# A change to a kernel

A Trainium2 kernel in Tile. Each change is traced through the code before it is run; then its result is given, and at the end why.

## The reference

~~~python
import math
import jax, jax.numpy as jnp
from jax import lax
import numpy as np
D_MODEL = 1024
BATCH = 1
SEQ = 512
DEPTH = 1
DEC_BATCH = 1
DEC_SEQ = 1024
PAST_LEN = 128
MIX_WIDTH = D_MODEL
HEAD_DIM = 64
N_HEADS = 8
N_KV = 2
GROUP = N_HEADS // N_KV
ATTN_WIDTH = N_HEADS * HEAD_DIM
CONV_CH = MIX_WIDTH - ATTN_WIDTH
CONV_K = 31
WINDOW = 128
BLOCK = 128
N_BUCKETS = 32
MAX_DISTANCE = 128
D_FF = 2816
FFN_CONV_K = 3
PROJ_WIDTH = ATTN_WIDTH + 2 * N_KV * HEAD_DIM + 2 * CONV_CH
EPS = 1e-6
NEG = -1e30
kernel_name = "hybrid_bidir_window_gqa_conformer_convffn"
def _rmsnorm(x, g):
    x32 = x.astype(jnp.float32)
    y = x32 * lax.rsqrt(jnp.mean(x32 * x32, axis=-1, keepdims=True) + EPS)
    return (y * g.astype(jnp.float32)).astype(x.dtype)
def _layernorm(x, g, b):
    x32 = x.astype(jnp.float32)
    mu = jnp.mean(x32, axis=-1, keepdims=True)
    xc = x32 - mu
    y = xc * lax.rsqrt(jnp.mean(xc * xc, axis=-1, keepdims=True) + EPS)
    return (y * g.astype(jnp.float32) + b.astype(jnp.float32)).astype(x.dtype)
def _dwconv(x, w, b):
    k = w.shape[0]
    pad = (k - 1) // 2
    y = lax.conv_general_dilated(
        x, w[:, None, :].astype(x.dtype), window_strides=(1,), padding=[(pad, pad)],
        dimension_numbers=("NWC", "WIO", "NWC"), feature_group_count=x.shape[-1])
    return y + b.astype(x.dtype)
def _t5_buckets(rel):
    nb = N_BUCKETS // 2
    ret = (rel > 0).astype(jnp.int32) * nb
    n = jnp.abs(rel)
    max_exact = nb // 2
    nf = jnp.maximum(n, 1).astype(jnp.float32)
    large = max_exact + (jnp.log(nf / max_exact) / math.log(MAX_DISTANCE / max_exact)
                         * (nb - max_exact)).astype(jnp.int32)
    large = jnp.minimum(large, nb - 1)
    return ret + jnp.where(n < max_exact, n, large)
def _band_bias(rel_bias):
    qi = jnp.arange(BLOCK, dtype=jnp.int32)[:, None]
    kj = jnp.arange(3 * BLOCK, dtype=jnp.int32)[None, :] - BLOCK
    rel = kj - qi
    vals = rel_bias.astype(jnp.float32)[_t5_buckets(rel)]
    vals = jnp.transpose(vals, (2, 0, 1)).reshape(N_KV, GROUP, BLOCK, 3 * BLOCK)
    band = jnp.abs(rel) <= WINDOW
    return vals, band
def _band_blocks(t, nb):
    b = t.shape[0]
    tp = jnp.pad(t, ((0, 0), (BLOCK, BLOCK), (0, 0), (0, 0))).reshape(b, nb + 2, BLOCK, N_KV, HEAD_DIM)
    return jnp.concatenate([tp[:, :-2], tp[:, 1:-1], tp[:, 2:]], axis=2)
def _window_attn(q, k, v, bias, band, sink):
    b, s, _ = q.shape
    nb = s // BLOCK
    qb = q.reshape(b, nb, BLOCK, N_KV, GROUP, HEAD_DIM)
    kb = _band_blocks(k.reshape(b, s, N_KV, HEAD_DIM), nb)
    vb = _band_blocks(v.reshape(b, s, N_KV, HEAD_DIM), nb)
    kpos = jnp.arange(nb)[:, None] * BLOCK + jnp.arange(3 * BLOCK)[None, :] - BLOCK
    kvalid = (kpos >= 0) & (kpos < s)
    mask = band[None] & kvalid[:, None, :]
    sc = jnp.einsum("bnqhgd,bnkhd->bnhgqk", qb, kb,
                    preferred_element_type=jnp.float32) * (HEAD_DIM ** -0.5)
    sc = sc + bias[None, None]
    sc = jnp.where(mask[None, :, None, None], sc, NEG)
    sk = sink.astype(jnp.float32).reshape(N_KV, GROUP, 1, 1)
    m = jnp.maximum(jnp.max(sc, axis=-1, keepdims=True), sk)
    p = jnp.exp(sc - m)
    denom = jnp.sum(p, axis=-1, keepdims=True) + jnp.exp(sk - m)
    p = (p / denom).astype(v.dtype)
    o = jnp.einsum("bnhgqk,bnkhd->bnqhgd", p, vb)
    return o.reshape(b, s, ATTN_WIDTH)
def _trunk(x, bias, band, norm_attn_g, w_in, attn_sink, conv_dw_w, conv_dw_b, conv_ln_g,
           conv_ln_b, w_out, norm_ffn_g, w_up, ffn_dw_w, ffn_dw_b, w_down, norm_final_g):
    kv_w = N_KV * HEAD_DIM
    for l in range(DEPTH):
        h = _rmsnorm(x, norm_attn_g[l])
        z = h @ w_in[l]
        q = z[..., :ATTN_WIDTH]
        k = z[..., ATTN_WIDTH:ATTN_WIDTH + kv_w]
        v = z[..., ATTN_WIDTH + kv_w:ATTN_WIDTH + 2 * kv_w]
        c0 = ATTN_WIDTH + 2 * kv_w
        ca = z[..., c0:c0 + CONV_CH]
        cb = z[..., c0 + CONV_CH:]
        a_out = _window_attn(q, k, v, bias, band, attn_sink[l])
        c = ca * jax.nn.sigmoid(cb)
        c = _dwconv(c, conv_dw_w[l], conv_dw_b[l])
        c = jax.nn.silu(_layernorm(c, conv_ln_g[l], conv_ln_b[l]))
        x = x + jnp.concatenate([a_out, c], axis=-1) @ w_out[l]
        h = _rmsnorm(x, norm_ffn_g[l])
        u = _dwconv(h @ w_up[l], ffn_dw_w[l], ffn_dw_b[l])
        x = x + (jax.nn.silu(u[..., :D_FF]) * u[..., D_FF:]) @ w_down[l]
    return _rmsnorm(x, norm_final_g)
def setup_inputs(seed: int = 0) -> dict:
    key = jax.random.key(seed)
    ks = jax.random.split(key, 20)
    f32 = jnp.float32
    nrm = lambda k, shape, scale: jax.random.normal(k, shape, f32) * scale
    return {
        "x_prompt": nrm(ks[0], (BATCH, SEQ, D_MODEL), 1.0),
        "x_sample": nrm(ks[1], (DEC_BATCH, DEC_SEQ, D_MODEL), 1.0),
        "rel_bias": nrm(ks[2], (N_BUCKETS, N_HEADS), 0.5),
        "norm_attn_g": 1.0 + nrm(ks[3], (DEPTH, D_MODEL), 0.02),
        "w_in": nrm(ks[4], (DEPTH, D_MODEL, PROJ_WIDTH), D_MODEL ** -0.5),
        "attn_sink": nrm(ks[5], (DEPTH, N_HEADS), 0.5),
        "conv_dw_w": nrm(ks[6], (DEPTH, CONV_K, CONV_CH), CONV_K ** -0.5),
        "conv_dw_b": nrm(ks[7], (DEPTH, CONV_CH), 0.02),
        "conv_ln_g": 1.0 + nrm(ks[8], (DEPTH, CONV_CH), 0.02),
        "conv_ln_b": nrm(ks[9], (DEPTH, CONV_CH), 0.02),
        "w_out": nrm(ks[10], (DEPTH, MIX_WIDTH, D_MODEL), MIX_WIDTH ** -0.5),
        "norm_ffn_g": 1.0 + nrm(ks[11], (DEPTH, D_MODEL), 0.02),
        "w_up": nrm(ks[12], (DEPTH, D_MODEL, 2 * D_FF), D_MODEL ** -0.5),
        "ffn_dw_w": nrm(ks[13], (DEPTH, FFN_CONV_K, 2 * D_FF), FFN_CONV_K ** -0.5),
        "ffn_dw_b": nrm(ks[14], (DEPTH, 2 * D_FF), 0.02),
        "w_down": nrm(ks[15], (DEPTH, D_FF, D_MODEL), D_FF ** -0.5),
        "norm_final_g": 1.0 + nrm(ks[16], (D_MODEL,), 0.02),
    }
def reference(x_prompt, x_sample, rel_bias, norm_attn_g, w_in, attn_sink, conv_dw_w, conv_dw_b,
              conv_ln_g, conv_ln_b, w_out, norm_ffn_g, w_up, ffn_dw_w, ffn_dw_b, w_down,
              norm_final_g):
    bias, band = _band_bias(rel_bias)
    y_prompt = _trunk(x_prompt, bias, band, norm_attn_g, w_in, attn_sink, conv_dw_w, conv_dw_b,
                      conv_ln_g, conv_ln_b, w_out, norm_ffn_g, w_up, ffn_dw_w, ffn_dw_b, w_down,
                      norm_final_g)
    y_sample = _trunk(x_sample, bias, band, norm_attn_g, w_in, attn_sink, conv_dw_w, conv_dw_b,
                      conv_ln_g, conv_ln_b, w_out, norm_ffn_g, w_up, ffn_dw_w, ffn_dw_b, w_down,
                      norm_final_g)
    return (y_prompt, y_sample)
_drawn_inputs = setup_inputs
def setup_inputs(seed=0):
    import zlib
    import numpy as np
    out = dict(_drawn_inputs(seed))
    spreads = {}
    factors = {'norm_attn_g': 5.847,
     'attn_sink': 8.0,
     'conv_dw_b': 13.579,
     'conv_ln_g': 20.672,
     'conv_ln_b': 20.55,
     'norm_ffn_g': 10.892,
     'ffn_dw_b': 11.234,
     'norm_final_g': 23.557}
    for name, (base, spread) in spreads.items():
        noise = np.random.default_rng([zlib.crc32(name.encode()), seed]).standard_normal(out[name].shape)
        drawn = base * np.exp(spread * noise) if base else spread * noise
        out[name] = __import__('jax').numpy.asarray(drawn.astype(out[name].dtype))
    for name, factor in factors.items():
        out[name] = (out[name] * factor).astype(out[name].dtype)
    return out
~~~

## The kernel

This version passes the check below. Parts that the changes do not touch are left out, as marked.

~~~python
from collections import deque
from contextlib import ExitStack
import concourse.bass as bass
import concourse.tile as tile
from concourse import mybir
from concourse._compat import with_exitstack
from concourse.masks import make_identity
F32 = mybir.dt.float32
F32R = mybir.dt.float32r
BF16 = mybir.dt.bfloat16
AF = mybir.ActivationFunctionType
ALU = mybir.AluOpType
P = 128
D = 1024
KC = D // P
NT = 512
HD = 64
NH = 8
NKV = 2
GRP = NH // NKV
ATT = NH * HD
CCH = 512
CK = 31
PAD = CK // 2
FF = 2816
NJ = FF // P
EPS = 1e-6
NEG = -1e30
QSCALE = HD ** -0.5
COL_K = ATT
COL_V = ATT + NKV * HD
# ... lines 32 to 39 stand in the diff
        for kind, (count, size) in classes.items():
            for i in range(count):
                self.free.append((f"{kind}{i}", size))
    def tile(self, shape, dt=F32, nbytes=4):
        need = nbytes
        for s in shape:
            need *= s
        fits = [s for s in self.free if s[1] >= need]
        if not fits:
            raise RuntimeError(f"no slot for {need} bytes")
        least = min(s[1] for s in fits)
        slot = next(s for s in fits if s[1] == least)
        self.free.remove(slot)
        self.n += 1
        return Held(self, slot, self.pool.tile([P] + list(shape), dt, tag=slot[0], name=f"{slot[0]}_{self.n}", bufs=1))
class Held:
    def __init__(self, slots, slot, t):
        self.slots, self.slot, self.t = slots, slot, t
    def __getitem__(self, i):
        return self.t[i]
    def __del__(self):
        self.slots.free.append(self.slot)
@with_exitstack
def tile_hybrid_encoder(ctx: ExitStack, tc: tile.TileContext, xs, rel_bias, norm_attn_g, w_in,
                        attn_sink, conv_dw_w, conv_dw_b, conv_ln_g, conv_ln_b, w_out, norm_ffn_g,
                        w_up, ffn_dw_w, ffn_dw_b, w_down, norm_final_g, onehot, outs):
    nc = tc.nc
    cst = ctx.enter_context(tc.tile_pool(name="cst", bufs=1))
    big = ctx.enter_context(tc.tile_pool(name="big", bufs=1))
# ... lines 69 to 75 stand in the diff
        return sb.tile(shape, dt)
    def sm(n):
        return sb.tile([n])
    def bank(pool=None):
        if pool is None:
            alone[0] += 1
            pool = (pa, pb, pa)[alone[0] % 3]
        return pool.tile([NT])
    GR = [dict(g=0, nN=1, nb=4, x=xs[0], o=outs[0], T=512), dict(g=1, nN=2, nb=8, x=xs[1], o=outs[1], T=1024)]
    ident = cst.tile([P, P], F32, name="ident")
    nhalf = cst.tile([P, 1], F32, name="nhalf")
# ... lines 87 to 89 left out
    def rstd_of(ss, n, out):
        nc.gpsimd.tensor_scalar(out, ss, 1.0 / n, EPS, op0=ALU.mult, op1=ALU.add)
        nc.gpsimd.tensor_tensor(out, out, nhalf[:], op=ALU.pow)
    def load_x(G, tt):
        x = sb.tile([D])
        nc.sync.dma_start(x[:], G["x"][tt * P:(tt + 1) * P, :])
        return x
    def chunk_raw(src, col):
        raw = sb.tile([KC, P])
        nc.sync.dma_start(raw[:], src[:, col:col + P].rearrange("(k p) c -> p k c", p=P))
        return raw
    def split(raw):
        shape = list(raw.t.shape[1:])
        hi, lo = sb.tile(shape, F32R), sb.tile(shape, F32R)
        nc.scalar.copy(hi[:], raw[:])
        nc.gpsimd.tensor_tensor(lo[:], raw[:], hi[:].bitcast(F32), op=ALU.subtract)
        return hi, lo
# ... lines 107 to 109 left out
    nconv = len(order)
# ... lines 111 to 115 left out
    raws, ws = {}, {}
    def want_raw(i):
        if i < nch and i not in raws and i not in ws:
            raws[i] = chunk_raw(w_in[0], order[i][2])
    def want_w(i):
        if i < nch and i not in ws:
            want_raw(i)
            ws[i] = split(raws.pop(i))
    xq = {0: [load_x(GR[0], tt) for tt in range(4)]}
    want_raw(0)
    make_identity(nc, ident)
    def rows_T(parts, out):
        r = sb.tile([P])
        n = 0
        for src, k in parts:
            nc.scalar.dma_start(r[n:n + k, :], src)
            n += k
        pt = bank()
        nc.tensor.transpose(pt[:, :n], r[:n, :], ident[:n, :n])
        nc.vector.tensor_copy(out, pt[:, :n])
# ... lines 136 to 139 left out
    gA, gF, cvb = vecs[:, 0:8], vecs[:, 8:16], vecs[:, 16:20]
    lng, lnb, fb = vecs[:, 20:24], vecs[:, 24:28], vecs[:, 28:72]
    def norm_in_place(x, k):
        ss, rs = sm(1), sm(1)
        junk = sb.tile([D], BF16, 2)
        if k % 2 == 0:
            nc.scalar.activation(junk[:], x[:], AF.Square, accum_out=ss[:])
        else:
            nc.vector.tensor_tensor_reduce(out=junk[:], in0=x[:], in1=x[:], scale=1.0, scalar=0.0,
                                           op0=ALU.mult, op1=ALU.add, accum_out=ss[:])
        rstd_of(ss[:], D, rs[:])
        nc.vector.tensor_scalar_mul(x[:], x[:], rs[:])
    def transposed(xn, g):
        h = []
        for kc in range(KC):
            pt = bank()
            for i in range(4):
                nc.tensor.transpose(pt[:, i * P:(i + 1) * P], xn[i][:, kc * P:(kc + 1) * P], ident[:])
            hi, lo = sb.tile([NT], F32R), sb.tile([NT], F32R)
            nc.scalar.activation(hi[:], pt[:], AF.Identity, scale=g[:, kc:kc + 1])
            nc.vector.scalar_tensor_tensor(lo[:], pt[:], g[:, kc:kc + 1], hi[:].bitcast(F32),
# ... lines 161 to 184 stand in the diff
            hi, lo = h[kc]
            nc.tensor.matmul(out, whi[:, kc, :], hi[:], start=(kc == 0), stop=False)
            nc.tensor.matmul(out, whi[:, kc, :], lo[:], start=False, stop=False)
            nc.tensor.matmul(out, wlo[:, kc, :], hi[:], start=False, stop=(kc == KC - 1))
# ... lines 189 to 194 stand in the diff
    pending, later, done = deque(), deque(), set()
    def conv_items(g, c, cp):
# ... lines 197 to 203 stand in the diff
            t = off[k]
# ... lines 205 to 215 stand in the diff
        yield cost
        k = 0
        for t in range(1, CK - noff):
            nc.vector.scalar_tensor_tensor(acc, cp[:, t:t + T], w(t), acc, op0=ALU.mult, op1=ALU.add)
            if t % 2 == 1 and k < noff:
                offload(k)
                k += 1
            yield cost
# ... lines 224 to 234 stand in the diff
            try:
                budget -= next(queue[0][1])
            except StopIteration:
                done.add(queue.popleft()[0])
    tanh_t, cpads, kt, vt = {}, {}, {}, {}
    def evac(kind, c, nt, src):
        g, n = (0, 0) if nt == 0 else (1, nt - 1)
        T = GR[g]["T"]
        cols = slice(n * NT, (n + 1) * NT)
        if kind == "cb":
            t = sb.tile([NT])
            nc.scalar.activation(t[:], src, AF.Tanh, scale=0.5)
            tanh_t[nt, c] = t
        elif kind == "ca":
            if n == 0:
                cp = sb.tile([T + 2 * PAD])
                nc.gpsimd.memset(cp[:, 0:PAD], 0.0)
                nc.gpsimd.memset(cp[:, PAD + T:2 * PAD + T], 0.0)
                cpads[g, c] = cp
            cp = cpads[g, c]
            nc.vector.scalar_tensor_tensor(cp[:, PAD + n * NT:PAD + (n + 1) * NT], tanh_t.pop((nt, c))[:], 1.0, src,
                                           op0=ALU.add, op1=ALU.mult)
        elif kind == "q":
            hi, lo = sb.tile([NT], F32R), sb.tile([NT], F32R)
            nc.scalar.activation(hi[:], src, AF.Identity, scale=QSCALE)
            nc.vector.scalar_tensor_tensor(lo[:], src, QSCALE, hi[:].bitcast(F32),
                                           op0=ALU.mult, op1=ALU.subtract)
            for e in range(2):
                for L, s in ((0, hi), (1, lo)):
                    nc.sync.dma_start(
                        qsd[nt][:, L * HD:(L + 1) * HD, 2 * c + e, :].rearrange("b p t -> p b t"),
                        s[e * HD:(e + 1) * HD, :].bitcast(F32).rearrange("p (b t) -> p b t", t=P))
        elif kind == "k":
            hi, lo = sb.tile([NT], F32R), sb.tile([NT], F32R)
            nc.scalar.copy(hi[:], src)
            nc.vector.tensor_tensor(lo[:], src, hi[:].bitcast(F32), op=ALU.subtract)
            for kv in range(NKV):
                if g == 0:
                    kt[0, kv] = [sb.tile([T], F32R) for _ in range(2)]
                for L, s in ((0, hi), (1, lo)):
                    src_k = s[kv * HD:(kv + 1) * HD, :].bitcast(F32)
                    if g == 0:
                        for half in range(2):
                            nc.sync.dma_start(kt[0, kv][L][half * HD:(half + 1) * HD, :].bitcast(F32), src_k)
                    else:
                        nc.sync.dma_start(ksd[:, kv, L, cols], src_k)
        else:
            vs = sb.tile([NT])
            nc.scalar.copy(vs[:], src)
            pt = bank(None if g == 0 else pb)
            for i in range(4):
                nc.tensor.transpose(pt[:, i * P:(i + 1) * P], vs[:, i * P:(i + 1) * P], ident[:])
            vh, vl = sb.tile([NT], F32R), sb.tile([NT], F32R)
            nc.scalar.copy(vh[:], pt[:])
            nc.vector.tensor_tensor(vl[:], pt[:], vh[:].bitcast(F32), op=ALU.subtract)
            if g == 0:
                vt[0] = (vh, vl)
            else:
                for L, v in ((0, vh), (1, vl)):
                    nc.sync.dma_start(vsd[:, n, L, :], v[:].bitcast(F32))
    h1 = {}
    def make_h1(nt):
# ... lines 297 to 303 stand in the diff
        proj(pp[:], ws[i], h1[nt])
        evac(kind, c, nt, pp[:])
        if kind == "ca" and nt != 1:
            g = 0 if nt == 0 else 1
            (pending, later)[g].append(((g, c), conv_items(g, c, cpads.pop((g, c)))))
        pump(budget)
    want_raw(1)
    make_h1(0)
    want_w(0)
    xq[1] = [load_x(GR[1], i) for i in range(4)]
    want_raw(2)
    want_w(1)
# ... lines 316 to 326 left out
    sinkb = cst.tile([P, NH], F32, name="sinkb")
    nc.scalar.dma_start(sinkb[:], attn_sink[0].partition_broadcast(P))
    nsink = cst.tile([P, NH], F32, name="nsink")
    nc.vector.tensor_scalar_mul(nsink[:], sinkb[:], -1.0)
    step(0, 0, 0.0)
    make_h1(1)
    step(1, 0, 0.0)
    want_w(2)
    xq[2] = [load_x(GR[1], 4 + i) for i in range(4)]
    step(2, 0, 4.5)
    step(0, 1, 4.5)
    make_h1(2)
    step(1, 1, 4.5)
    want_raw(3)
    step(0, 2, 4.5)
    ws.pop(0)
    want_w(3)
    step(1, 2, 4.5)
    ws.pop(1)
    step(2, 1, 4.5)
    step(2, 2, 4.5)
    ws.pop(2)
    def bias_to_dram():
        oh = sb.tile([NT])
        nc.scalar.dma_start(oh[:33, :], onehot)
        rb = cst.tile([33, NH], F32, name="rb")
        nc.scalar.dma_start(rb[:32, :], rel_bias)
        nc.vector.memset(rb[32:33, :], NEG)
        pbk = bank()
        nc.tensor.matmul(pbk[:NH, :], rb[:33, :], oh[:33, :], start=True, stop=True)
        bv = sb.tile([NT])
        nc.vector.tensor_copy(bv[:NH, :], pbk[:NH, :])
        bvd = dr.tile([NH, NT], F32, name="bvd")
        nc.scalar.dma_start(bvd[:], bv[:NH, :])
        d = dr.tile([P, NH, NT], F32, name="bbd")
# ... lines 362 to 364 left out
    for i in range(3, nconv):
        want_raw(i + 1)
        for nt in range(3):
            step(i, nt, 4.6)
            if nt == 0:
                want_w(i + 1)
        ws.pop(i)
    for i in range(nconv, nconv + 6):
        want_raw(i + 1)
        step(i, 0, 4.5)
        want_w(i + 1)
        ws.pop(i)
    h1.pop(0)
    bias = []
    b0 = bbd[:]
    def load_bias():
        for h in range(NH):
            bt = sb.tile([3 * P])
            nc.scalar.dma_start(bt[:], bass.AP(b0.tensor, b0.offset + h * NT + P - 1, [[NH * NT - 1, P], [1, 3 * P]]))
            bias.append(bt)
    load_bias()
# ... lines 386 to 397 stand in the diff
    def scores(u):
# ... lines 399 to 410 stand in the diff
        for j in range(GRP):
# ... lines 412 to 418 stand in the diff
                out=p[:, :nk], in0=sc[:, :nk], in1=bias[h][:, off:off + nk], scale=1.0,
                scalar=-3.0e38, op0=ALU.add, op1=ALU.max, accum_out=mx[:, j:j + 1])
            pr.append(p)
        nc.vector.scalar_tensor_tensor(negm[:], mx[:], -1.0, nsink[:, hs], op0=ALU.mult, op1=ALU.min)
        nc.vector.tensor_tensor(es[:], sinkb[:, hs], negm[:], op=ALU.add)
        for j in range(GRP):
            nc.scalar.activation(pr[j][:, :nk], pr[j][:, :nk], AF.Exp, bias=negm[:, j:j + 1],
                                 accum_out=den[:, j:j + 1])
        nc.scalar.activation(es[:], es[:], AF.Exp)
        nc.vector.tensor_tensor(den[:], den[:], es[:], op=ALU.add)
        nc.vector.reciprocal(den[:], den[:])
# ... lines 430 to 445 stand in the diff
        for n, k in enumerate(kts):
            pt = bank(pa)
            for j in range(GRP):
                nc.tensor.transpose(pt[:, j * P:(j + 1) * P], pr[j][:, n * P:(n + 1) * P], ident[:])
            hi, lo = sb.tile([NT], F32R), sb.tile([NT], F32R)
            nc.scalar.copy(hi[:], pt[:])
            nc.vector.tensor_tensor(lo[:], pt[:], hi[:].bitcast(F32), op=ALU.subtract)
            if n == 0:
                po = bank(pa)
            cs = slice((k % 4) * P, (k % 4 + 1) * P)
            vh, vl = (v[:, cs] for v in vt[nt0 + k // 4])
            last = n == len(kts) - 1
            nc.tensor.matmul(po[:], vh, hi[:], start=(n == 0), stop=False)
            nc.tensor.matmul(po[:], vl, hi[:], start=False, stop=False)
# ... lines 460 to 471 stand in the diff
        for c in range(4):
            nc.tensor.transpose(pt[:, c * P:(c + 1) * P], cv[:, c, :], ident[:])
        st, mv, rs = sm(6), sm(2), sm(1)
        nc.vector.bn_stats(st[:], pt[:])
        nc.vector.bn_aggr(mv[:], st[:])
        rstd_of(mv[:, 1:2], 1.0, rs[:])
        xh = sb.tile([CCH])
        nc.vector.tensor_scalar(xh[:], pt[:], mv[:, 0:1], rs[:], op0=ALU.subtract, op1=ALU.mult)
        p2 = bank(pb)
        for c in range(4):
            nc.tensor.transpose(p2[:, c * P:(c + 1) * P], xh[:, c * P:(c + 1) * P], ident[:])
        y, t = sb.tile([4, P]), sb.tile([4, P])
        for c in range(4):
            nc.scalar.activation(y[:, c, :], p2[:, c * P:(c + 1) * P], AF.Identity,
# ... lines 486 to 508 stand in the diff
                x1[i] = x
            else:
                nc.sync.dma_start(x1d[b], x[:])
            ss = sm(1)
# ... lines 513 to 530 stand in the diff
            for L in range(2):
                for half in range(2):
                    nc.sync.dma_start(kt[1, kv][L][half * HD:(half + 1) * HD, :].bitcast(F32), ksd[:, kv, L, :])
        for n in range(2):
            vt[1 + n] = (sb.tile([NT], F32R), sb.tile([NT], F32R))
# ... lines 536 to 576 stand in the diff
        if k not in x1:
            x1[k] = sb.tile([D])
            nc.sync.dma_start(x1[k][:], x1d[k - 4])
    def make_h2(g, n, keep):
        ts = []
        for i in range(n * 4, n * 4 + 4):
            k = i if g == 0 else 4 + i
            a = sb.tile([D])
            if keep:
                load_x1(k)
                src = x1[k]
            else:
                src = a
# ... lines 590 to 596 stand in the diff
        if k < len(seq):
            upr[k, half] = chunk_raw(w_up[0], half * FF + seq[k][1] * P)
    def want_up(k, half):
        if k < len(seq):
            upw[k, half] = split(upr.pop((k, half)))
    def want_dn_raw(k):
        j = seq[k][1]
        dnr[k] = []
        for n in range(2):
            raw = sb.tile([NT])
            nc.sync.dma_start(raw[:], w_down[0, j * P:(j + 1) * P, n * NT:(n + 1) * NT])
            dnr[k].append(raw)
    def split_dn(k):
        return [split(r) for r in dnr.pop(k)]
    def up_half(k, half):
        G, j = seq[k]
        g, nN = G["g"], G["nN"]
        w = upw.pop((k, half))
        pu = []
        for n in range(nN):
            pu.append(bank(pa))
            proj(pu[n][:], w, h2[g, n])
        f = half * NJ + j
        w = lambda t: fw[:, t * 44 + f:t * 44 + f + 1]
        us = []
        def tap(u, c0, c1, src, t):
            nc.vector.scalar_tensor_tensor(u[:, c0:c1], src, w(t), u[:, c0:c1], op0=ALU.mult, op1=ALU.add)
        for n in range(nN):
            u = sb.tile([NT])
            nc.scalar.activation(u[:], pu[n][:], AF.Identity, scale=w(1), bias=fb[:, f:f + 1])
            tap(u, 1, NT, pu[n][:, 0:NT - 1], 0)
            if n > 0:
                tap(u, 0, 1, pu[n - 1][:, NT - 1:NT], 0)
            tap(u, 0, NT - 1, pu[n][:, 1:NT], 2)
            if n < nN - 1:
                tap(u, NT - 1, NT, pu[n + 1][:, 0:1], 2)
            us.append(u)
        return us
    def gate(ug, uv):
        gs = []
        for a, b in zip(ug, uv):
            t = sb.tile([NT])
            nc.scalar.activation(t[:], a[:], AF.Tanh, scale=0.5)
            nc.vector.scalar_tensor_tensor(t[:], t[:], 1.0, a[:], op0=ALU.add, op1=ALU.mult)
            nc.vector.tensor_tensor(t[:], t[:], b[:], op=ALU.mult)
            hi, lo = sb.tile([NT], F32R), sb.tile([NT], F32R)
            nc.scalar.copy(hi[:], t[:])
            nc.gpsimd.tensor_tensor(lo[:], t[:], hi[:].bitcast(F32), op=ALU.subtract)
            gs.append((hi, lo))
        return gs
    def down(G, parts, fin):
        base = 4 * G["g"]
        for tt in range(G["nb"]):
            acc = x1[base + tt]
            c = slice((tt % 4) * P, (tt % 4 + 1) * P)
            for n in range(2):
                pd = down_bank()
                s = slice(n * NT, (n + 1) * NT)
                for x, (gs, wd) in enumerate(parts):
                    hi, lo = gs[tt // 4]
                    wh, wl = wd[n]
                    nc.tensor.matmul(pd[:], hi[:, c], wh[:], start=(x == 0), stop=False)
                    nc.tensor.matmul(pd[:], hi[:, c], wl[:], start=False, stop=False)
                    nc.tensor.matmul(pd[:], lo[:, c], wh[:], start=False, stop=(x == len(parts) - 1))
                nc.vector.tensor_tensor(acc[:, s], pd[:], acc[:, s], op=ALU.add)
            if fin is not None:
                ss, rs = sm(1), sm(1)
                o = sb.tile([D])
                nc.scalar.activation(o[:], acc[:], AF.Square, accum_out=ss[:])
                rstd_of(ss[:], D, rs[:])
                nc.vector.scalar_tensor_tensor(o[:], acc[:], rs[:], fin[:], op0=ALU.mult, op1=ALU.mult)
                nc.sync.dma_start(G["o"][tt * P:(tt + 1) * P, :], o[:])
                x1.pop(base + tt)
    pe_, turn = [], [0]
    def down_bank():
# ... lines 672 to 693 stand in the diff
            h2.pop((G["g"], n))
        fin = sb.tile([D])
        nc.scalar.dma_start(fin[:], norm_final_g.partition_broadcast(P))
        parts = [(x, split_dn(kk)) for x, kk in prev]
        prev.clear()
        down(G, parts, fin)
    for half in range(2):
        want_up_raw(0, half)
    for half in range(2):
# ... lines 703 to 745 stand in the diff
        load_x1(k)
    for k in range(NJ, 2 * NJ):
        ffn_step(k)
    ffn_end(GR[1])
_NAMES = ["x_prompt", "x_sample", "rel_bias", "norm_attn_g", "w_in", "attn_sink", "conv_dw_w",
          "conv_dw_b", "conv_ln_g", "conv_ln_b", "w_out", "norm_ffn_g", "w_up", "ffn_dw_w",
          "ffn_dw_b", "w_down", "norm_final_g"]
def _window_onehot(np):
    oh = np.zeros((33, 512), np.float32)
    edges = (8, 12, 16, 23, 32, 46, 64, 91)
    for i in range(511):
# ... lines 757 to 784 left out
~~~

## The check

Each version is built for the chip and then run in the instruction-level simulator with its race detector on. The run must end, and the outputs must be finite and agree with the reference within bounds. A version can fail by a data race, a semaphore race, a deadlock, NaN or inf, wrong values, a read of memory that it has not written, or a refusal by the build. The simulator fills memory that was never written with NaN and refuses most reads of bytes that still belong to an earlier tile. Tile gives a tile its slot at its first write; tiles of one tag take their slots in the order in which the code first writes them, while other ready work may be reordered; a deadlock over slots is found when the kernel is built. The race detector takes semaphore waits and drains, with what follows from them, as order. Queue order serves between TensorE's matmuls and transposes, except in the row-tile case below; on another engine it does not order a compute instruction's write after an earlier compute instruction's read, whatever the distance. It also counts as data races, when nothing orders them, two engines on one PSUM bank and 32-partition quadrant, reads included; two matmuls from different row tiles of one tiling mode into one bank and quadrant; and two Pool instructions in which different Q7 cores both read or both write the same 16 partitions, the cores being counted from each operand's start partition. A wait on an engine's compute instruction covers its earlier compute instructions. Most reads of SBUF or PSUM bytes last written under another tensor's name are refused, padding included.

## Change 1, to the kernel above

~~~diff
--- before.py
+++ after.py
@@ -32,8 +32,13 @@
 COL_CA = ATT + 2 * NKV * HD
 COL_CB = COL_CA + CCH
 NOFF = (0, 8)
-UN = [0, 0, 1, 1, 1, 0, 1, 1, 1, 0, 1, 1]
-PF = 6.0
+UN = [1, 1, 1, 1, 2, 2]
+PB = 3.0
+PC = 8.0
+PF = 3.5
+U0 = 3
+WOJ = 6
+KEEP = set(range(12))
 class Slots:
     def __init__(self, pool, classes):
         self.pool, self.free, self.n = pool, [], 0
@@ -69,7 +74,7 @@
     dr = ctx.enter_context(tc.tile_pool(name="dr", bufs=1, space=bass.MemoryType.DRAM))
     ps = ctx.enter_context(tc.tile_pool(name="ps", bufs=1, space=bass.MemoryType.PSUM))
     psc_pool = tc.alloc_tile_pool(name="psc", bufs=1, space=bass.MemoryType.PSUM)
-    sb = Slots(big, dict(q=(31, 4096), c=(4, 4224), h=(29, 2048), d=(2, 2176), s=(32, 64)))
+    sb = Slots(big, dict(q=(15, 4096), c=(4, 4224), h=(61, 2048), d=(2, 2176), s=(32, 64)))
     pa, pb = Slots(ps, dict(a=(4, 2048))), Slots(ps, dict(b=(2, 2048)))
     alone = [0]
     def t4(shape, dt=F32):
@@ -161,24 +166,6 @@
                                            op0=ALU.mult, op1=ALU.subtract)
             h.append((hi, lo))
         return h
-    class Pair:
-        def __init__(self, t, n):
-            self.t, self.n = t, n
-        def __getitem__(self, i):
-            return self.t[:, self.n, :]
-    def transposed4(xn, g):
-        h = []
-        for kc in range(KC):
-            pt = bank()
-            for i in range(4):
-                nc.tensor.transpose(pt[:, i * P:(i + 1) * P], xn[i][:, kc * P:(kc + 1) * P], ident[:])
-            hl = sb.tile([2, NT], F32R)
-            hi, lo = Pair(hl, 0), Pair(hl, 1)
-            nc.scalar.activation(hi[:], pt[:], AF.Identity, scale=g[:, kc:kc + 1])
-            nc.vector.scalar_tensor_tensor(lo[:], pt[:], g[:, kc:kc + 1], hi[:].bitcast(F32),
-                                           op0=ALU.mult, op1=ALU.subtract)
-            h.append((hi, lo))
-        return h
     def proj(out, w, h):
         whi, wlo = w
         for kc in range(KC):
@@ -189,6 +176,7 @@
     qsd = [dr.tile([4, P, NH, P], F32, name=f"qsd{i}") for i in range(3)]
     vsd = dr.tile([P, 2, 2, NT], F32, name="vsd")
     ksd = dr.tile([HD, NKV, 2, 1024], F32, name="ksd")
+    catd = dr.tile([8, P, 2, 4 * P], F32, name="catd")
     cvd = [dr.tile([P, 4, G["T"]], F32, name=f"cvd{G['g']}") for G in GR]
     x1d = dr.tile([8, P, D], F32, name="x1d")
     rs2 = cst.tile([P, 12], F32, name="rs2")
@@ -197,7 +185,7 @@
         T = GR[g]["T"]
         w = lambda t: cvw[:, t * 4 + c:t * 4 + c + 1]
         cost = 0.13 + T / 960.0
-        pacc = sb.tile([T])
+        pacc = [sb.tile([NT]) for _ in range(T // NT)]
         noff = NOFF[g]
         off = list(range(CK - noff, CK))
         def offload(k):
@@ -205,11 +193,11 @@
             for n in range(T // NT):
                 a, e = n * NT, (n + 1) * NT
                 if k == 0:
-                    nc.scalar.activation(pacc[:, a:e], cp[:, t + a:t + e], AF.Identity, scale=w(t))
+                    nc.scalar.activation(pacc[n][:], cp[:, t + a:t + e], AF.Identity, scale=w(t))
                 else:
                     pr = sb.tile([NT])
                     nc.scalar.activation(pr[:], cp[:, t + a:t + e], AF.Identity, scale=w(t))
-                    nc.gpsimd.tensor_tensor(pacc[:, a:e], pacc[:, a:e], pr[:], op=ALU.add)
+                    nc.gpsimd.tensor_tensor(pacc[n][:], pacc[n][:], pr[:], op=ALU.add)
         hold = psc_pool.tile([P, 2 * NT], F32, tag="c", name=f"cv_{g}_{c}", bufs=1)
         acc = hold[:, :T]
         nc.vector.tensor_scalar(acc, cp[:, 0:T], w(0), cvb[:, c:c + 1], op0=ALU.mult, op1=ALU.add)
@@ -224,11 +212,13 @@
         while k < noff:
             offload(k)
             k += 1
-        if noff:
-            nc.vector.tensor_tensor(pacc[:], acc, pacc[:], op=ALU.add)
-        else:
-            nc.scalar.copy(pacc[:], acc)
-        nc.sync.dma_start(cvd[g][:, c, :], pacc[:])
+        for n, p in enumerate(pacc):
+            cols = slice(n * NT, (n + 1) * NT)
+            if noff:
+                nc.vector.tensor_tensor(p[:], acc[:, cols], p[:], op=ALU.add)
+            else:
+                nc.scalar.copy(p[:], acc[:, cols])
+            nc.sync.dma_start(cvd[g][:, c, cols], p[:])
         yield cost
     def pump(budget, queue=pending):
         while queue and budget > 0:
@@ -297,7 +287,7 @@
         xt = xq.pop(nt)
         for k, x in enumerate(xt):
             norm_in_place(x, k)
-        h1[nt] = (transposed if nt == 0 else transposed4)(xt, gA)
+        h1[nt] = transposed(xt, gA)
     def step(i, nt, budget):
         kind, c, col = order[i]
         pp = bank(None if i < nconv + 6 else pb)
@@ -386,12 +376,13 @@
     blocks = [(G, b) for G in GR for b in range(G["nb"])]
     NB = len(blocks)
     qt, cats, units = {}, {}, {}
-    def load_q(i):
-        if i < NB and i not in qt:
-            q = sb.tile([NH, P], F32R)
+    def load_q(u):
+        if u < 2 * NB and u not in qt:
+            q = sb.tile([GRP, P], F32R)
+            i, kv = divmod(u, 2)
             nt, b = divmod(i, 4)
-            nc.sync.dma_start(q[:].bitcast(F32), qsd[nt][b])
-            qt[i] = q
+            nc.sync.dma_start(q[:].bitcast(F32), qsd[nt][b, :, kv * GRP:(kv + 1) * GRP, :])
+            qt[u] = q
     def window(i):
         G, b = blocks[i]
         return [k for k in (b - 1, b, b + 1) if 0 <= k < G["nb"]]
@@ -399,12 +390,13 @@
         if u >= 2 * NB:
             return
         i, kv = divmod(u, 2)
-        load_q(i)
+        load_q(u)
+        load_q(u + 1)
         G, b = blocks[i]
         kts = window(i)
         k0, nk = kts[0] * P, len(kts) * P
         off = (kts[0] - b + 1) * P
-        q = qt[i]
+        q = qt.pop(u)
         mx, negm, den, es = sm(GRP), sm(GRP), sm(GRP), sm(GRP)
         hs = slice(kv * GRP, (kv + 1) * GRP)
         pr = []
@@ -412,7 +404,7 @@
             h = kv * GRP + j
             sc = bank(pa)
             for L in range(2):
-                nc.tensor.matmul(sc[:, :nk], q[:, h, :], kt[G["g"], kv][L][:, k0:k0 + nk],
+                nc.tensor.matmul(sc[:, :nk], q[:, j, :], kt[G["g"], kv][L][:, k0:k0 + nk],
                                  start=(L == 0), stop=(L == 1))
             p = sb.tile([3 * P])
             nc.vector.tensor_tensor_reduce(
@@ -430,16 +422,15 @@
         for j in range(GRP):
             nc.scalar.activation(pr[j][:, :nk], pr[j][:, :nk], AF.Identity, scale=den[:, j:j + 1])
         units[u] = pr
-        if kv == 1:
-            qt[i] = None
-    def cat_of(i):
-        if i not in cats:
-            cats[i] = (sb.tile([KC, P], F32R), sb.tile([KC, P], F32R))
-        return cats[i]
+    def cat_of(i, part):
+        if (i, part) not in cats:
+            cats[i, part] = (sb.tile([4, P], F32R), sb.tile([4, P], F32R))
+        return cats[i, part]
     def values(u):
         i, kv = divmod(u, 2)
+        G, b = blocks[i]
         kts = window(i)
-        cat = cat_of(i)
+        cat = cat_of(i, 0)
         pr = units.pop(u)
         nt0 = 0 if i < 4 else 1
         po = None
@@ -460,12 +451,20 @@
             nc.tensor.matmul(po[:], vh, lo[:], start=False, stop=last)
         rows = slice(kv * HD, (kv + 1) * HD)
         src = po[rows, :].rearrange("p (j t) -> p j t", t=P)
-        nc.scalar.copy(cat[0][rows, 0:4, :], src)
-        nc.vector.tensor_tensor(cat[1][rows, 0:4, :], src, cat[0][rows, 0:4, :].bitcast(F32),
+        nc.scalar.copy(cat[0][rows, :, :], src)
+        nc.vector.tensor_tensor(cat[1][rows, :, :], src, cat[0][rows, :, :].bitcast(F32),
                                 op=ALU.subtract)
+        if kv == 1 and G["g"] == 1:
+            cat = cats.pop((i, 0))
+            for L in range(2):
+                nc.sync.dma_start(catd[b, :, L, :].rearrange("p (j t) -> p j t", t=P), cat[L][:].bitcast(F32))
+    def load_cat(i):
+        cats[i, 0] = (sb.tile([4, P], F32R), sb.tile([4, P], F32R))
+        for L in range(2):
+            nc.sync.dma_start(cats[i, 0][L][:].bitcast(F32), catd[blocks[i][1], :, L, :].rearrange("p (j t) -> p j t", t=P))
     def conv_norm(i):
         G, b = blocks[i]
-        cat = cat_of(i)
+        cat = cat_of(i, 1)
         cv = sb.tile([4, P])
         nc.sync.dma_start(cv[:], cvd[G["g"]][:, :, b * P:(b + 1) * P])
         pt = bank(pb)
@@ -486,23 +485,22 @@
                                  scale=lng[:, c:c + 1], bias=lnb[:, c:c + 1])
         nc.scalar.activation(t[:], y[:], AF.Tanh)
         nc.vector.scalar_tensor_tensor(t[:], t[:], 1.0, y[:], op0=ALU.add, op1=ALU.mult)
-        nc.scalar.copy(cat[0][:, 4:8, :], t[:])
-        nc.vector.tensor_tensor(cat[1][:, 4:8, :], t[:], cat[0][:, 4:8, :].bitcast(F32), op=ALU.subtract)
-    xr, x1 = {}, {}
-    KEEP = {0, 1, 2, 3, 11}
+        nc.scalar.copy(cat[0][:], t[:])
+        nc.vector.tensor_tensor(cat[1][:], t[:], cat[0][:].bitcast(F32), op=ALU.subtract)
+    xr, x1, wo = {}, {}, {}
     def out_half(i, n, pool):
         G, b = blocks[i]
-        cat = cats[i]
-        if n == 0:
+        if i not in xr:
             xr[i] = load_x(G, b)
         x = xr[i]
         po = pool.tile([NT])
         s = slice(n * NT, (n + 1) * NT)
         for kc in range(KC):
-            wh, wl = (w[:, s] for w in wo[kc])
-            nc.tensor.matmul(po[:], cat[0][:, kc, :], wh, start=(kc == 0), stop=False)
-            nc.tensor.matmul(po[:], cat[0][:, kc, :], wl, start=False, stop=False)
-            nc.tensor.matmul(po[:], cat[1][:, kc, :], wh, start=False, stop=(kc == KC - 1))
+            wh, wl = wo[kc, n]
+            ch, cl = (t[:, kc % 4, :] for t in cats[i, kc // 4])
+            nc.tensor.matmul(po[:], ch, wh[:], start=(kc == 0), stop=False)
+            nc.tensor.matmul(po[:], ch, wl[:], start=False, stop=False)
+            nc.tensor.matmul(po[:], cl, wh[:], start=False, stop=(kc == KC - 1))
         nc.vector.tensor_tensor(x[:, s], po[:], x[:, s], op=ALU.add)
         if n == 1:
             if i in KEEP:
@@ -513,18 +511,18 @@
             junk = sb.tile([D], BF16, 2)
             nc.scalar.activation(junk[:], x[:], AF.Square, accum_out=ss[:])
             rstd_of(ss[:], D, rs2[:, i:i + 1])
-            cats.pop(i)
+            cats.pop((i, 0)), cats.pop((i, 1))
             xr.pop(i)
-    wo = []
-    def load_wo(kc):
-        raw = sb.tile([D])
+    def load_wo(kc, n):
+        raw = sb.tile([NT])
+        s = slice(n * NT, (n + 1) * NT)
         if kc < 4:
             for kv in range(NKV):
                 r0 = (kv * GRP + kc) * HD
-                nc.sync.dma_start(raw[kv * HD:(kv + 1) * HD, :], w_out[0, r0:r0 + HD, :])
+                nc.sync.dma_start(raw[kv * HD:(kv + 1) * HD, :], w_out[0, r0:r0 + HD, s])
         else:
-            nc.sync.dma_start(raw[:], w_out[0, kc * P:(kc + 1) * P, :])
-        wo.append(split(raw))
+            nc.sync.dma_start(raw[:], w_out[0, kc * P:(kc + 1) * P, s])
+        wo[kc, n] = split(raw)
     def load_kv():
         for kv in range(NKV):
             kt[1, kv] = [sb.tile([1024], F32R) for _ in range(2)]
@@ -536,41 +534,39 @@
             for L in range(2):
                 nc.sync.dma_start(vt[1 + n][L][:].bitcast(F32), vsd[:, n, L, :])
     u = 0
-    for s_ in range(12):
+    for s_ in range(6):
         i = nconv + 6 + s_
         want_raw(i + 1)
         for _ in range(UN[s_]):
             if u == 0:
                 scores(0)
-            load_q((u + 2) // 2)
             if u < 7:
                 scores(u + 1)
             values(u)
             u += 1
-        step(i, 1 + s_ // 6, 3.0)
+        step(i, 1, PB)
         want_w(i + 1)
         ws.pop(i)
-        if s_ == 5:
-            h1.pop(1)
-        if 6 <= s_ < 10:
-            load_wo(s_ - 6)
+    h1.pop(1)
+    pump(1e9)
+    kt.clear(), vt.clear(), qt.clear(), bias.clear()
+    for s_ in range(6):
+        i = nconv + 12 + s_
+        want_raw(i + 1)
+        if s_ < 4:
+            for kc in range(4):
+                load_wo((s_ % 2) * 4 + kc, s_ // 2)
+            conv_norm(s_)
+        step(i, 2, 0.0)
+        want_w(i + 1)
+        ws.pop(i)
+        if 2 <= s_:
+            out_half(s_ - 2, 0, pb)
+        if s_ >= 3:
+            out_half(s_ - 3, 1, pb)
+        pump(PC, later)
     h1.pop(2)
-    pump(1e9)
-    for kc in range(4, KC):
-        load_wo(kc)
-    conv_norm(0)
-    conv_norm(1)
-    while u < 8:
-        if u < 7:
-            scores(u + 1)
-        values(u)
-        u += 1
-    kt.clear(), vt.clear(), bias.clear(), qt.clear()
-    for i in range(4):
-        if i + 2 < 4:
-            conv_norm(i + 2)
-        out_half(i, 0, pb)
-        out_half(i, 1, pb)
+    out_half(3, 1, pb)
     wo.clear()
     h2 = {}
     def load_x1(k):
@@ -590,7 +586,7 @@
                 nc.sync.dma_start(a[:], x1d[k - 4])
             nc.vector.tensor_scalar_mul(a[:], src[:], rs2[:, k:k + 1])
             ts.append(a)
-        h2[g, n] = transposed4(ts, gF)
+        h2[g, n] = transposed(ts, gF)
     seq = [(G, j) for G in GR for j in range(NJ)]
     upr, upw, dnr, accs = {}, {}, {}, {}
     def want_up_raw(k, half):
@@ -672,22 +668,30 @@
         turn[0] += 1
         return (pb if not pe_ or turn[0] % 2 else pe_[0]).tile([NT])
     prev = []
-    def ffn_step(k):
+    def ffn_step(k, extra=()):
         G, j = seq[k]
         g = G["g"]
+        extra = list(extra)
         want_up_raw(k + 1, 1)
         ug = up_half(k, 0)
         want_up(k + 1, 0)
         want_dn_raw(k)
+        if extra:
+            extra.pop(0)()
         if g == 0:
             pump(PF, later)
         uv = up_half(k, 1)
         want_up_raw(k + 2, 0)
         want_up(k + 1, 1)
         gs = gate(ug, uv)
-        if prev and j not in (0, NJ - 1):
-            gp, kp = prev.pop()
-            down(G, [(gp, split_dn(kp))], None)
+        if extra:
+            extra.pop(0)()
+        if g == 0:
+            pump(PF, later)
+        if len(prev) == 2 - g and j not in (0, NJ - 1):
+            parts = [(x, split_dn(kk)) for x, kk in prev]
+            prev.clear()
+            down(G, parts, None)
         prev.append((gs, k))
     def ffn_end(G):
         for n in range(G["nN"]):
@@ -703,43 +707,38 @@
         want_up(0, half)
     want_up_raw(1, 0)
     make_h2(0, 0, True)
+    load_kv()
+    load_bias()
     for k in range(NJ):
-        if k == NJ - 2:
-            pump(1e9, later)
-            load_bias()
-            load_kv()
+        ex = []
+        u = k - U0 + 8
+        if u == 8:
             scores(8)
-        if k == NJ - 1:
-            scores(9)
-        ffn_step(k)
+        if 8 <= u < 24:
+            def one(u=u):
+                scores(u + 1)
+            ex = [one, lambda u=u: values(u)]
+        if u >= 24:
+            if u == 24:
+                kt.clear(), vt.clear(), qt.clear(), bias.clear()
+            for m in range(WOJ * (u - 24), min(16, WOJ * (u - 23))):
+                load_wo(m // 2, m % 2)
+        ffn_step(k, ex)
+    pump(1e9, later)
     psc_pool.release()
     psd = ctx.enter_context(tc.tile_pool(name="psd", bufs=1, space=bass.MemoryType.PSUM, reuse_waits="tile"))
     pe_.append(Slots(psd, dict(e=(2, 2048))))
-    scores(10)
     conv_norm(4)
-    values(8)
+    load_cat(4)
     ffn_end(GR[0])
-    for kc in range(4):
-        load_wo(kc)
-    scores(11)
-    values(9)
-    for kc in range(4, KC):
-        load_wo(kc)
-    outs_q = deque()
-    normed = 5
-    for u in range(10, 2 * NB):
-        i, kv = divmod(u, 2)
-        load_q((u + 3) // 2)
-        scores(u + 2)
-        if kv == 0:
-            conv_norm(i)
-        values(u)
-        if i >= 5:
-            out_half(i - 1, kv, pe_[0])
-    kt.clear(), vt.clear(), qt.clear(), bias.clear()
-    make_h2(1, 0, False)
-    out_half(NB - 1, 0, pe_[0])
-    out_half(NB - 1, 1, pe_[0])
+    for i in range(4, NB):
+        if i + 1 < NB:
+            conv_norm(i + 1)
+            load_cat(i + 1)
+        if i == 8:
+            make_h2(1, 0, True)
+        for n in range(2):
+            out_half(i, n, pe_[0])
     wo.clear()
     make_h2(1, 1, True)
     for k in range(4, 8):
~~~

### Trace

1. Hunks in order.
 - Constants: UN has six entries; PB, PC, U0, WOJ are new; KEEP covers all 12 blocks.
 - Slots: `q=(15, 4096)`, `h=(61, 2048)`; c, d, s unchanged.
 - `Pair` and `transposed4` are removed; every h1/h2 takes 16 h tiles.
 - DRAM tile `catd` [8,P,2,512] is new.
 - `pacc` becomes a list of [NT] tiles, stored to `cvd` per half.
 - q is loaded per unit, and cats are keyed (block, part).
 - For group 1, `values` stores the attention half to `catd`, and `load_cat` reads it back.
 - `wo` is keyed (kc, n).
 - Group 0 attention overlaps nt 1, and its output overlaps nt 2. Group 1 attention and the `wo` reload are threaded through FFN steps of group 0. `down` takes two parts for g=0.

2. Space. Old: 31*4096 + 4*4224 + 29*2048 + 2*2176 + 32*64 = 209664. New: 61440 + 16896 + 124928 + 4352 + 2048 = 209664. The bytes are equal and no constant tile is added. The limit now is the slot count, since `tile` raises when nothing fits. A small request takes h, then d, then q, then c.

3. Projection phase. Three h1 hold 48 h. Up to three tanh tiles and one pacc bring 52, and junk or bias transients stay under 61. q: ws 0..2 take 6, xq 4: 10 of 15. Group 0 `cp` is 542*4 = 2168 bytes, which fits d. A group 0 conv has 32 items of 0.66, about 21, against 6 steps of about 4.6 per channel, so two d slots suffice and pending is nearly empty by the end. Lines 316 to 326 are left out; nothing is inferred from them.

4. First s_ loop. h1[1] and h1[2] 32, kt 4, vt 2, bias 8 = 46. At u=0 in `values`: two units of four pr (8), one q, cat 2, hi/lo old and new 4 = 61. At u=6 cats have 8: 67. The excess goes to 2 d and about 4 q; q otherwise holds ws 2 and raw 1. No raise. UN sums to 8, so u ends at 8 and `values(7)` is issued before `kt.clear()`.

5. Is `load_q(8)` early? `scores(7)` is issued at s_=5, u=6, and loads unit 8: `qsd[1][0, :, 0:4, :]`, before the step of s_=5. These heads come from q chunks c=0 and 1 of nt 1. The `order` list is left out. With q chunks in ascending order, before or after k and v, both chunks are written by s_=3. The tile is dropped by `qt.clear()` and reloaded by `scores(8)`, so its value feeds nothing.

6. Conv interleaving on the single "c" PSUM tile. With two generators half done, the second one's `hold` would have to wait for the first one's. `pump(1e9)` empties pending before the first `pump(PC, later)`, steps in the second loop pump pending with 0.0, and `pump(1e9, later)` precedes `psc_pool.release()`. Only one `hold` lives at a time. `pacc[n]` is first written at k == 0 by `offload`, or for noff 0 by the final copy; the sums and the store follow per half. `conv_norm(0)` comes after that drain, `conv_norm(4)` after the later drain.

7. Second loop. s_=0 and 1 load `wo` kc 0..7 for n=0; s_=2 and 3 load n=1. `out_half(0, 0)` runs at s_=2 and `out_half(0, 1)` at s_=3: each has its eight pairs, and cats (i,1) are written earlier. Smalls at s_=3: cats 16, h1[2] 16, wo 32, pacc 2, conv_norm temporaries 4 = 70, seven above h+d. q holds ws 2, raw 1, xr 1, so 11 of 15. At the split in `want_w` the temporaries are gone. `out_half(3, 1)` follows the loop, then `wo.clear()`.

8. q slots in FFN group 0. x1 4; `kt[1]` tiles are 4096 bytes, so 4; weights: two split halves 4 plus two raws = 6, and the splits again reach 6. Total 14 of 15. `make_h2(0, 0, True)` needs 4+5+4 = 13 before `load_kv`. After conv 0 of group 1 ends a c slot is also free.

9. Smalls there. h2 16, vt 4, bias 8, q 1, pr 8, pacc 2 = 39; prev gs and raws 8, current raws 2, ug and uv 2, gs 2 = 53; cat 2 and hi/lo 4 in `values` = 59 of 63. At `down` only one unit remains and wd adds up to 8, which stays below. At k=21: h2 16, wo 32, pacc at most 2, FFN about 11 = 61, with q and c spare.

10. Unit indices. u = k + 5, so k=3 gives 8 and k=18 gives 23; `scores(24)` returns. At k=19..21 m runs 0..5, 6..11, 12..15: all 16 pairs. `values(u)` reads units[u], issued one step before. pa: `values` holds po, old pt, new pt = 3 of 4; up_half has released its bank.

11. `catd`. kv=0 writes rows 0..63 of both cats, kv=1 rows 64..127, then the pop stores [P,4,P] into `catd[b]`. `load_cat(4..11)` reads b 0..7, all stored by k=18; Tile orders the DRAM accesses. The popped tiles stay referenced by local `cat` through the DMA. The F32 bitcast loads into F32R tiles match how q and kt arrive. DMA touches only SBUF and DRAM, so the Trainium skill's PSUM page raises no objection to this path.

12. Tail. i=8: x1 4, weights 5, four a = 13. `make_h2(1, 1, True)`: x1 8, weights 5, a 4 = 17, against 15 q plus 4 c, all freed by the conv drain. FFN group 1: 8+6 = 14. Smalls: h2 32, wo 32 cleared before the second h2; inside the loop wo 32 + h2 16 + cats 8 + temporaries 4 = 60. KEEP covers all, so `x1d` is never read.

13. `down` grouping. g=0: even j from 2 to 20 consumes two, leaving 20 and 21 for `ffn_end`. g=1: j=1..20 consumes one, leaving 20 and 21. No channel is lost; start and stop follow x. `out_half` and `conv_norm` use pb within two banks, and `evac` of v holds pp and pt, two of pb.

14. GpSimd takes only SBUF operands starting at partition 0, `pacc[n]` included; PSUM reads of `acc` stay on VectorE and ScalarE. Each slot is freed after its last use in code order, so code order is a valid schedule and no slot cycle appears. The riskiest access is the `catd` round trip, closed by the store after kv == 1 ahead of every `load_cat`. Next is the q count, 14 of 15. The forecast is a pass.

Verdict before the run: it passes the check (chance of passing: 83 in 100).

### Result

The version passed the check.

## Why change 1 passed

A near version produced NaN or inf:

~~~text
NonfiniteError: x1d_107 has 131072 nan elements, 100%
~~~

From that version to this one:

~~~diff
--- before.py
+++ after.py
@@ -737,5 +737,5 @@
             load_cat(i + 1)
         if i == 8:
-            make_h2(1, 0, False)
+            make_h2(1, 0, True)
         for n in range(2):
             out_half(i, n, pe_[0])
~~~

One place where this change can break is the hand-over of the residual rows. `out_half` either keeps a block, `x1[i] = x`, or stores it with `nc.sync.dma_start(x1d[b], x[:])`. With `KEEP = set(range(12))` the store branch is never taken, so no line writes `x1d`. The consumer must therefore use the kept tiles.

At `if i == 8:` the loop has finished both halves of blocks 4 to 7, so `x1` and `rs2` hold them. `make_h2(1, 0, True)` then calls `load_x1(k)`, whose `if k not in x1` is false for k = 4..7, and `src = x1[k]` reads the kept tiles. The later `make_h2(1, 1, True)` does the same for blocks 8 to 11.

The near version differs only in `make_h2(1, 0, False)`. That takes `src = a`, filled by `nc.sync.dma_start(a[:], x1d[k - 4])`. Its message counts 131072 nan elements, which is 128 × 1024: one whole block of `x1d`. The rule comes from the check: memory never written holds NaN.

The earlier kernel kept only `{0, 1, 2, 3, 11}`. Blocks 4 to 7 went to `x1d` there, so its `False` read written rows. Changing `KEEP` made the flag at this call decisive.

The trace in hindsight. The forecast was right. Step 12 decided it: "KEEP covers all, so `x1d` is never read". The conclusion holds, but the reason is short. The near version has the same `KEEP` and does read `x1d`; the `True` in `make_h2(1, 0, True)` is also needed, and the step does not quote it. Step 14 named the `catd` round trip and the slot count as riskiest, not this hand-over. One clause of step 10 is false: `units[u]` is not always issued one step before, since `scores(8)` runs at k = 3, in the same step as `values(8)`; it still comes first, so the conclusion holds. The 209664 bytes, the 67 and 70 small tiles, 14 of 15 q slots and u = k + 5 all recount. Step 5 depends on `order`, which is left out, though it shows the value is dropped by `qt.clear()`. The pass settles the doubts about slots, `catd` order and pool release in the simulator only; a chip was not run.

To carry over. When a change widens the set of blocks kept on chip and so stops their spill to DRAM, check the flag of every consumer call: one left on the reload path reads a buffer that nothing writes.
